# Rebalancing the FFN sub-blocks between plain and seven-product tiles, with new down-projection gap placement, earlier token-half sums and a different engine for one norm's accumulation

A Trainium2 kernel in Tile, reviewed for correctness before it was run.

## The reference

~~~python
import math
import jax, jax.numpy as jnp
from jax import lax
import numpy as np
D_MODEL = 1024
BATCH = 1
SEQ = 512
DEPTH = 2
CHUNK = 64
Q_BLOCK = 128
N_MIXERS = 2
N_RET_LAYERS = (DEPTH + 1) // 2
N_DIFF_LAYERS = DEPTH // 2
MIX_WIDTH = D_MODEL
MEM_LEN = 256
MEM_HEADS = 4
MEM_HEAD_DIM = 64
MEM_WIDTH = MEM_HEADS * MEM_HEAD_DIM
MAIN_WIDTH = MIX_WIDTH - MEM_WIDTH
RET_HEADS = 6
RET_V_DIM = MAIN_WIDTH // RET_HEADS
RET_QK_DIM = RET_V_DIM // 2
DIFF_HEADS = 6
DIFF_HEAD_DIM = MAIN_WIDTH // (2 * DIFF_HEADS)
DIFF_V_DIM = 2 * DIFF_HEAD_DIM
IN_WIDTH = 3 * MAIN_WIDTH + MEM_WIDTH
FFN_DIM = -(-8 * D_MODEL // (3 * 256)) * 256
EPS = 1e-6
kernel_name = 'hybrid_retention_diffattn_block'
def rms_norm(x, w):
    x32 = x.astype(jnp.float32)
    y = x32 * lax.rsqrt(jnp.mean(x32 * x32, axis=-1, keepdims=True) + EPS)
    return (y * w.astype(jnp.float32)).astype(x.dtype)
def retention(q, k, v):
    B, S, H, dk = q.shape
    dv = v.shape[-1]
    nc = S // CHUNK
    dt = q.dtype
    log_gamma = jnp.log(1.0 - 2.0 ** (-5.0 - jnp.arange(H, dtype=jnp.float32)))
    k = k * (dk ** -0.5)
    q = q.reshape(B, nc, CHUNK, H, dk)
    k = k.reshape(B, nc, CHUNK, H, dk)
    v = v.reshape(B, nc, CHUNK, H, dv)
    pos = jnp.arange(CHUNK, dtype=jnp.float32)
    d_in = jnp.exp(log_gamma[:, None, None] * jnp.abs(pos[:, None] - pos[None, :])).astype(dt)
    s_in = jnp.einsum('bnihd,bnjhd->bnhij', q, k) * d_in
    o_in = jnp.einsum('bnhij,bnjhe->bnihe', s_in, v)
    k_dec = jnp.exp(log_gamma[:, None] * (CHUNK - 1 - pos)[None, :]).astype(dt)
    kv = jnp.einsum('bnjhd,hj,bnjhe->bnhde', k, k_dec, v)
    chunk_dec = jnp.exp(log_gamma * CHUNK).astype(dt)[:, None, None]
    def step(state, kv_c):
        return state * chunk_dec + kv_c, state
    init = jnp.zeros((B, H, dk, dv), dtype=kv.dtype)
    _, prev = lax.scan(step, init, jnp.moveaxis(kv, 1, 0))
    prev = jnp.moveaxis(prev, 0, 1)
    q_dec = jnp.exp(log_gamma[:, None] * (pos + 1.0)[None, :]).astype(dt)
    o_x = jnp.einsum('bnihd,hi,bnhde->bnihe', q, q_dec, prev)
    return (o_in + o_x).reshape(B, S, H, dv)
def diff_attention(q, k, v, lam):
    B, S, H, _, d = q.shape
    nb = S // Q_BLOCK
    slopes = 2.0 ** (-8.0 * jnp.arange(1, H + 1, dtype=jnp.float32) / H)
    s_pos = jnp.arange(S)
    s_chunk = s_pos // CHUNK
    qb = jnp.moveaxis(q.reshape(B, nb, Q_BLOCK, H, 2, d), 1, 0)
    starts = jnp.arange(nb, dtype=jnp.int32) * Q_BLOCK
    scale = d ** -0.5
    def block(args):
        qblk, t0 = args
        t = t0 + jnp.arange(Q_BLOCK)
        sc = jnp.einsum('bihcd,bjhcd->bhcij', qblk, k).astype(jnp.float32) * scale
        dist = jnp.abs(t[:, None] - s_pos[None, :]).astype(jnp.float32)
        bias = -slopes[:, None, None] * dist[None]
        allowed = s_chunk[None, :] <= (t // CHUNK)[:, None]
        sc = jnp.where(allowed, sc + bias[None, :, None], -jnp.inf)
        p = jax.nn.softmax(sc, axis=-1)
        a = p[:, :, 0] - lam * p[:, :, 1]
        return jnp.einsum('bhij,bjhe->bihe', a.astype(v.dtype), v)
    o = lax.map(block, (qb, starts))
    return jnp.moveaxis(o, 0, 1).reshape(B, S, H, v.shape[-1])
def memory_attention(qc, mk, mv):
    sc = jnp.einsum('bshd,bmhd->bhsm', qc, mk).astype(jnp.float32) * (qc.shape[-1] ** -0.5)
    p = jax.nn.softmax(sc, axis=-1).astype(mv.dtype)
    return jnp.einsum('bhsm,bmhd->bshd', p, mv)
def setup_inputs(seed: int = 0) -> dict:
    key = jax.random.key(seed)
    ks = jax.random.split(key, 24)
    n = jax.random.normal
    f = jnp.float32
    def gain(k, shape):
        return 1.0 + 0.02 * n(k, shape, f)
    return {
        'x': n(ks[0], (BATCH, SEQ, D_MODEL), f),
        'mem': n(ks[1], (BATCH, MEM_LEN, D_MODEL), f),
        'attn_norm_w': gain(ks[2], (DEPTH, D_MODEL)),
        'w_in': n(ks[3], (DEPTH, D_MODEL, IN_WIDTH), f) * D_MODEL ** -0.5,
        'w_out': n(ks[4], (DEPTH, MIX_WIDTH, D_MODEL), f) * MIX_WIDTH ** -0.5,
        'mem_norm_w': gain(ks[5], (D_MODEL,)),
        'w_mem_kv': n(ks[6], (DEPTH, D_MODEL, 2 * MEM_WIDTH), f) * D_MODEL ** -0.5,
        'mem_q_norm_w': gain(ks[7], (DEPTH, MEM_HEAD_DIM)),
        'mem_k_norm_w': gain(ks[8], (DEPTH, MEM_HEAD_DIM)),
        'ret_gn_w': gain(ks[9], (N_RET_LAYERS, RET_HEADS, RET_V_DIM)),
        'diff_q_norm_w': gain(ks[10], (N_DIFF_LAYERS, DIFF_HEAD_DIM)),
        'diff_k_norm_w': gain(ks[11], (N_DIFF_LAYERS, DIFF_HEAD_DIM)),
        'diff_lambda_q1': 0.1 * n(ks[12], (N_DIFF_LAYERS, DIFF_HEAD_DIM), f),
        'diff_lambda_k1': 0.1 * n(ks[13], (N_DIFF_LAYERS, DIFF_HEAD_DIM), f),
        'diff_lambda_q2': 0.1 * n(ks[14], (N_DIFF_LAYERS, DIFF_HEAD_DIM), f),
        'diff_lambda_k2': 0.1 * n(ks[15], (N_DIFF_LAYERS, DIFF_HEAD_DIM), f),
        'diff_subln_w': gain(ks[16], (N_DIFF_LAYERS, DIFF_V_DIM)),
        'ffn_norm_w': gain(ks[17], (DEPTH, D_MODEL)),
        'w_gate_up': n(ks[18], (DEPTH, D_MODEL, 2 * FFN_DIM), f) * D_MODEL ** -0.5,
        'w_down': n(ks[19], (DEPTH, FFN_DIM, D_MODEL), f) * FFN_DIM ** -0.5,
    }
def reference(x, mem, attn_norm_w, w_in, w_out, mem_norm_w, w_mem_kv, mem_q_norm_w,
              mem_k_norm_w, ret_gn_w, diff_q_norm_w, diff_k_norm_w, diff_lambda_q1,
              diff_lambda_k1, diff_lambda_q2, diff_lambda_k2, diff_subln_w, ffn_norm_w,
              w_gate_up, w_down):
    B, S, _ = x.shape
    M = mem.shape[1]
    memn = rms_norm(mem, mem_norm_w)
    for layer in range(DEPTH):
        h = rms_norm(x, attn_norm_w[layer])
        u = h @ w_in[layer]
        j = layer // N_MIXERS
        if layer % N_MIXERS == 0:
            nqk = RET_HEADS * RET_QK_DIM
            q = u[..., :nqk].reshape(B, S, RET_HEADS, RET_QK_DIM)
            k = u[..., nqk:2 * nqk].reshape(B, S, RET_HEADS, RET_QK_DIM)
            v = u[..., 2 * nqk:2 * nqk + MAIN_WIDTH].reshape(B, S, RET_HEADS, RET_V_DIM)
            g = u[..., 2 * nqk + MAIN_WIDTH:3 * MAIN_WIDTH]
            o = rms_norm(retention(q, k, v), ret_gn_w[j])
            o_main = jax.nn.silu(g) * o.reshape(B, S, MAIN_WIDTH)
        else:
            q = u[..., :MAIN_WIDTH].reshape(B, S, DIFF_HEADS, 2, DIFF_HEAD_DIM)
            k = u[..., MAIN_WIDTH:2 * MAIN_WIDTH].reshape(B, S, DIFF_HEADS, 2, DIFF_HEAD_DIM)
            v = u[..., 2 * MAIN_WIDTH:3 * MAIN_WIDTH].reshape(B, S, DIFF_HEADS, DIFF_V_DIM)
            q = rms_norm(q, diff_q_norm_w[j])
            k = rms_norm(k, diff_k_norm_w[j])
            lambda_init = 0.8 - 0.6 * math.exp(-0.3 * layer)
            lq1 = diff_lambda_q1[j].astype(jnp.float32)
            lk1 = diff_lambda_k1[j].astype(jnp.float32)
            lq2 = diff_lambda_q2[j].astype(jnp.float32)
            lk2 = diff_lambda_k2[j].astype(jnp.float32)
            lam = jnp.exp(jnp.sum(lq1 * lk1)) - jnp.exp(jnp.sum(lq2 * lk2)) + lambda_init
            o = rms_norm(diff_attention(q, k, v, lam), diff_subln_w[j]) * (1.0 - lambda_init)
            o_main = o.reshape(B, S, MAIN_WIDTH)
        qc = rms_norm(u[..., 3 * MAIN_WIDTH:].reshape(B, S, MEM_HEADS, MEM_HEAD_DIM), mem_q_norm_w[layer])
        mkv = memn @ w_mem_kv[layer]
        mk = rms_norm(mkv[..., :MEM_WIDTH].reshape(B, M, MEM_HEADS, MEM_HEAD_DIM), mem_k_norm_w[layer])
        mv = mkv[..., MEM_WIDTH:].reshape(B, M, MEM_HEADS, MEM_HEAD_DIM)
        o_mem = memory_attention(qc, mk, mv).reshape(B, S, MEM_WIDTH)
        x = x + jnp.concatenate([o_main, o_mem], axis=-1) @ w_out[layer]
        h = rms_norm(x, ffn_norm_w[layer])
        gu = h @ w_gate_up[layer]
        x = x + (jax.nn.silu(gu[..., :FFN_DIM]) * gu[..., FFN_DIM:]) @ w_down[layer]
    return x
_drawn_inputs = setup_inputs
def setup_inputs(seed=0):
    import zlib
    import numpy as np
    out = dict(_drawn_inputs(seed))
    spreads = {}
    factors = {'mem_norm_w': 8.0,
     'mem_q_norm_w': 8.0,
     'mem_k_norm_w': 8.0,
     'ret_gn_w': 4.634,
     'diff_q_norm_w': 5.833,
     'diff_k_norm_w': 6.27,
     'diff_lambda_q2': 200.0,
     'diff_subln_w': 109.597,
     'ffn_norm_w': 2.803,
     'diff_lambda_q1': 2.959}
    for name, (base, spread) in spreads.items():
        noise = np.random.default_rng([zlib.crc32(name.encode()), seed]).standard_normal(out[name].shape)
        drawn = base * np.exp(spread * noise) if base else spread * noise
        out[name] = __import__('jax').numpy.asarray(drawn.astype(out[name].dtype))
    for name, factor in factors.items():
        out[name] = (out[name] * factor).astype(out[name].dtype)
    return out
~~~

## The kernel before

This version passed the check below.

Parts that the change does not touch are left out, as marked.

~~~python
import heapq
import math
from contextlib import ExitStack
import numpy as np
import concourse.bass as bass
import concourse.tile as tile
from concourse import mybir
from concourse._compat import with_exitstack
from concourse.masks import make_identity
F32 = mybir.dt.float32
F32R = mybir.dt.float32r
AF = mybir.ActivationFunctionType
ALU = mybir.AluOpType
AX = mybir.AxisListType
P = 128
D = 1024
T = 512
M = 256
KT = D // P
TT = T // P
DEPTH = 2
H = 6
HM = 4
DH = 64
MAIN = 768
FFN = 2816
NF = FFN // P
EPS = 1e-6
LAM_INIT = 0.8 - 0.6 * math.exp(-0.3)
HALF = (slice(0, 64), slice(64, 128))
SUBS = ((0, 3), (3, 10), (10, 15), (15, 22))
HT = T // 2
KH = KT // 2
CW = 1024
C_ATT, C_FFN, C_MEM = 0, 16, 32
C_MQ, C_MK, C_GN, C_DQ, C_DK, C_SUB, C_LAM = 40, 42, 44, 50, 51, 52, 53
NPAR = C_LAM + 4 * DH
def in_blocks(layer):
    r = lambda a, n: list(range(a, a + n))
    if layer == 0:
        out = [("v1", r(1280, 256) + r(2304, 256)), ("v0", r(768, 512))]
        for p in range(3):
            out += [(f"q{p}", r(p * P, P)), (f"k{p}", r(384 + p * P, P))]
        out += [(f"g{h}", r(1536 + h * P, P)) for h in range(H)]
    else:
        q0, q1, q2 = [(f"qk{p}", r(p * 256, 256) + r(768 + p * 256, 256)) for p in range(3)]
        v0, v1, qc = ("v0", r(1536, 512)), ("v1", r(2048, 256)), ("qc", r(2304, 256))
        out = [qc, v0, q0, q1, q2, v1]
    return out
KV_AT = (2, 0)
def chunk_specs():
    specs = []
    r = lambda a, n: list(range(a, a + n))
    for l in range(DEPTH):
        for j, (name, cols) in enumerate(in_blocks(l)):
            if j == KV_AT[l]:
                for i in range(4):
                    specs.append((("kv", l, i), "w_mem_kv", l, i * 256, 2, r(0, 512)))
            n = len(cols) // P
            for i in range(n):
                specs.append((("in", l, name, i), "w_in", l, i * (D // n), KT // n, cols))
        for d in range(KT):
            specs.append((("out", l, d), "w_out", l, 0, KT, r(d * P, P)))
        for s, (f0, f1) in enumerate(SUBS):
            for f in range(f0, f1):
                for u in range(2):
                    if s == 0:
                        specs.append((("gu", l, f, u), "w_gate_up", l, 0, KT, r(u * FFN + f * P, P)))
                    else:
                        both = r(f * P, P) + r(FFN + f * P, P)
                        specs.append((("st", l, f, u), "w_gate_up", l, u * KH * P, KH, both))
    for l in range(DEPTH):
        for s, (f0, f1) in enumerate(SUBS):
            for d in range(KT):
                for z, (a, b) in enumerate(pieces(s)):
                    specs.append((("down", l, s, d, z), "w_down", l, (f0 + a) * P, b - a, r(d * P, P)))
    return specs
def pieces(s):
    n = SUBS[s][1] - SUBS[s][0]
    return (0, (n + 1) // 2), ((n + 1) // 2, n)
def gaps(s):
    n = 3 * (SUBS[s][1] - SUBS[s][0])
    places = [[] for _ in range(n + 1)]
    for i, z in enumerate((d, z) for d in range(KT) for z in range(2)):
        places[1 + i * n // (2 * KT)].append(z)
    return places
def y_tag(s, i):
    return "qk" if s % 2 else "zo" if i < 3 else "tab" if s and i == 3 else "qk"
SPECS = chunk_specs()
INDEX = {s[0]: i for i, s in enumerate(SPECS)}
RING = INDEX["down", 0, 0, 0, 0]
NOUT = 4
DELAY = {("pe", "act"): 0.20, ("pe", "dve"): 0.20, ("act", "pe"): 0.23, ("act", "dve"): 0.14,
         ("act", "pool"): 0.17, ("dve", "pe"): 0.20, ("dve", "act"): 0.13, ("dve", "pool"): 0.16,
         ("dve", "dve"): 0.12, ("pool", "pe"): 0.20, ("pool", "dve"): 0.06, ("pool", "act"): 0.08}
EARLY = 0.1
BACKLOG = 4.0
LATER = 4.0
TURNS = ("wr", "wh", "wl")
def region(ap):
    step = ap.ap[0][0]
    lo = ap.offset % step
    return ap.tensor.name, lo, lo + 1 + sum(s * (n - 1) for s, n in ap.ap[1:])
def free_size(ap):
    n = 1
    for d in ap.shape[1:]:
        n *= d
    return n
class Weave:
    def __init__(self):
        self.n, self.q = 0, []
        self.clock = {"pe": 0.0, "dve": 0.0, "act": 0.0, "pool": 0.0, "dma": 0.0}
        self.written = {}
        self.slots, self.slot, self.seen = {}, {}, {}
        self.port = {"dve": [], "pool": []}
        self.last = self.cur = self.now = 0.0
    @property
    def t(self):
        return self.clock["pe"]
    def ready(self, *aps):
        return max([end + DELAY.get((by, "pe"), 2.0) for ap in aps for _, _, end, by in self.written[region(ap)[0]]])
    def add(self, gen, delay=0.2):
        heapq.heappush(self.q, (max(self.now, self.t) + delay, self.n, gen))
        self.n += 1
    def page(self, tag, bufs, name):
        slots = self.slots.setdefault(tag, [[0.0, "pe"] for _ in range(bufs)])
        self.slot[name] = old = slots[0] if tag in TURNS else min(slots)
        slots.append(slots.pop(0))
        self.written[name] = [(0, 1 << 20, *old)]
    def run(self, engine, us, outs, ins, port=False):
        start = self.clock[engine]
        banks = [self.seen.setdefault(region(ap)[0], {}) for ap in ins + outs if ap.tensor.name.startswith("ps_")]
        for z in banks:
            for by, end in z.items():
                if by != engine and "pe" not in (by, engine):
                    start = max(start, end + DELAY[by, engine])
        for ap in ins + outs:
            name, lo, hi = region(ap)
            for a, b, end, by in self.written.get(name, ()):
                if a < hi and lo < b:
                    start = max(start, end + (2.0 if by == "dma" else DELAY.get((by, engine), 0.0)))
        if port:
            other = self.port["pool" if engine == "dve" else "dve"]
            for a, b in other:
                if a < start + us and start < b:
                    start = b
            self.port[engine] = self.port[engine][-40:] + [(start, start + us)]
        end = self.clock[engine] = start + us
        for z in banks:
            z[engine] = end
        for ap in ins + outs:
            z = self.slot.get(ap.tensor.name)
            if z is not None and end > z[0]:
                z[:] = end, engine
        for ap in outs:
            name, lo, hi = region(ap)
            w = [z for z in self.written.get(name, ()) if z[0] < lo or z[1] > hi]
            self.written[name] = w + [(lo, hi, end, engine)]
        self.last = end
        self.cur = max(self.cur, end + 0.2)
    def backlog(self):
        return max(self.clock["dve"], self.clock["act"]) - max(self.now, self.t)
    def step(self):
        due, _, gen = heapq.heappop(self.q)
        self.now = max(self.now, self.t, due - EARLY)
        self.cur = 0.0
        try:
            delay = next(gen)
        except StopIteration:
            return
        due = max(self.now, self.cur) if delay is None else self.now + max(delay, EARLY + 0.1)
        heapq.heappush(self.q, (due, self.n, gen))
        self.n += 1
    def pump(self):
        self.now = self.t
        while self.q and self.q[0][0] <= self.t + EARLY:
            self.step()
    def until(self, cond):
        self.now = self.t
        for _ in range(100000):
# ... lines 181 to 216 left out
def body(ctx: ExitStack, tc: tile.TileContext, x_d, mem_d, w_d, par_d, dec_d, ali_d, out_d):
    nc = tc.nc
    const = ctx.enter_context(tc.tile_pool(name="const", bufs=1))
    sb = ctx.enter_context(tc.tile_pool(name="sb", bufs=1))
    ps = ctx.enter_context(tc.tile_pool(name="ps", bufs=1, space=bass.MemoryType.PSUM))
    W = Weave()
    V, A, G = Engine(W, "dve", nc.vector), Engine(W, "act", nc.scalar), Engine(W, "pool", nc.gpsimd)
    TE, DMA = Engine(W, "pe", nc.tensor), Engine(W, "dma", nc.sync)
# ... lines 225 to 228 left out
    def page(tag, shape, bufs, dt=F32):
        z = sb.tile(shape, dt, tag=tag, name=nm(tag), bufs=bufs)
        W.page(tag, bufs, region(z[:, 0:1])[0])
        return z
    CAP = {"wk": 13, "qk": 16, "zo": 6, "tab": 3, "ps": 8, "acc": 6, "o": 2}
# ... lines 234 to 270 left out
    def bank():
        b = ps.tile([P, 512], F32, tag="ps", name=nm("ps"), bufs=CAP["ps"])
# ... lines 273 to 279 left out
    ident = const.tile([P, P], F32, name="ident")
    make_identity(nc, ident)
    ones_r = const.tile([P, P], F32R, name="ones")
    ones = f(ones_r)
    nc.vector.memset(ones, 1.0)
    mhalf = const.tile([P, 16], F32, name="mhalf")
    nc.vector.memset(mhalf, -0.5)
    mv = const.tile([P, 2, HM, 2, DH], F32R, name="mv")
    mkY = [const.tile([P, 2, M], F32R, name=f"mkY{c}") for c in range(2)]
    mkL = [const.tile([P, 2, M], F32R, name=f"mkL{c}") for c in range(2)]
    xT = [const.tile([P, T], F32, name=f"xT{k}") for k in range(KT)]
    par = const.tile([P, NPAR], F32, name="par")
    der = const.tile([P, 8], F32, name="der")
# ... lines 293 to 387 left out
            wH, wL = [z[:, s.start % n_page:(s.stop - 1) % n_page + 1] for z in pages[s.start // n_page]]
            split_h(wH, raw[:, s])
            yield
            if key[1] == 1 and (key[0] == "in" or key[0] == "out" and key[2] <= NOUT):
                G.tensor_tensor(wL, raw[:, s], f(wH), op=ALU.subtract)
            else:
                split_l(wH, wL, raw[:, s])
        kk, w = SPECS[i][4], n // SPECS[i][4]
        staged[i] = [[pages[k * w // n_page][j][:, k * w % n_page:k * w % n_page + w] for k in range(kk)] for j in range(2)]
        load_chunk(i + 3)
    def chunk(*key, ahead=2):
        i = INDEX[key]
        for j in range(ahead + 1 if i > 2 else 2):
            begin(i + j)
        return staged.at(i)
    def xw_page():
        return page("xw", [P, T], 2 * KT, F32R)
    class Norm:
        pass
    def token_norm(srcs, ntok, out, bc=False, sq_sum=None, after=lambda: None):
        n = ntok // P
        if sq_sum is None:
            yield from take(tab=2)
            sq_sum = tab([P, T])
            A.activation(sq_sum, srcs[0], AF.Square)
            for src in srcs[1:]:
                sq = tab([P, T])
                A.activation(sq, src, AF.Square)
                yield
                G.tensor_tensor(sq_sum, sq_sum, sq, op=ALU.add)
            G.tensor_tensor(sq_sum[:, :ntok], sq_sum[:, :ntok], sq_sum[:, ntok:], op=ALU.add)
            give("tab", 1)
            after()
        W.cur = W.ready(sq_sum)
        yield
        yield from take(ps=1)
        pr = bank()
        for t in range(n):
            TE.matmul(pr[:, t:t + 1], lhsT=sq_sum[:, t * P:(t + 1) * P], rhs=ones[:, 0:1], start=True, stop=True)
        give("tab", 1)
        yield
        m, e, r = [page("r", [P, TT], 10)[:, :n] for _ in range(3)]
        V.tensor_scalar(m, pr[:, :n], 1.0 / D, EPS, op0=ALU.mult, op1=ALU.add)
        V.tensor_scalar(e, m, EPS, None, op0=ALU.mult)
        give("ps", 1)
        yield
        power(r, m, n)
        out.em, out.r = e, r
        if bc:
            yield from free_norm(out, out)
    def free_norm(nrm, out):
        while not hasattr(nrm, "r"):
            yield 0.5
        W.cur = W.ready(nrm.r)
        yield
        yield from take(wk=2)
        dH, dL = wk([P, T], F32R), wk([P, T], F32R)
        cols = [slice(t * P, (t + 1) * P) for t in range(TT)]
        for t, c in enumerate(cols):
            V.tensor_scalar(dH[:, c], ident, nrm.r[:, t:t + 1], None, op0=ALU.mult)
        for t, c in enumerate(cols):
            V.scalar_tensor_tensor(dL[:, c], ident, nrm.r[:, t:t + 1], f(dH[:, c]), op0=ALU.mult, op1=ALU.subtract)
        yield
        yield from take(ps=1, tab=1)
        pb = bank()
        TE.matmul(pb, lhsT=ones_r, rhs=dH, start=True, stop=False)
        TE.matmul(pb, lhsT=ones_r, rhs=dL, start=False, stop=True)
        give("wk", 2)
        yield
        bc = tab([P, T])
        A.activation(bc, pb, AF.Copy)
        out.bc = bc
        give("ps", 1)
    class NormX:
        def __init__(self, c, bc=False, later=0.0):
            self.c, self.bc, self.xw, self.nrm, self.sums, self.later = c, bc, Store(), Norm(), 0, later
        def add(self, k):
            W.add(self.tile(k))
        def tile(self, k):
            W.cur = W.ready(xT[k])
            yield
            h_, l_ = xw_page(), xw_page()
            yield from split((h_, l_, xT[k], col(self.c + k)))
            self.xw[k] = h_, l_
            while k > 0 and self.sums == 0:
                yield 0.3
            if self.later:
                yield self.later
            yield from take(tab=1)
            sq = tab([P, T])
            A.activation(sq, xT[k], AF.Square)
            if k == 0:
                self.sq_sum = sq
            else:
                yield
                G.tensor_tensor(self.sq_sum, self.sq_sum, sq, op=ALU.add)
                give("tab", 1)
            self.sums += 1
            if self.sums == KT:
                W.add(token_norm(None, T, self.nrm, self.bc, self.sq_sum), 0.0)
    def tok_block(layer, name, xw, evac, first=False):
        accs = []
        for i in range(4):
            wH, wL = chunk("in", layer, name, i)
            order = [(t, kk) for t in range(TT) for kk in range(2)]
            for t, kk in sorted(order, key=lambda z: z[1]) if first and i < 3 else order:
                if i == 0 and kk == 0:
                    accs.append(acc())
                k, ts = 2 * i + kk, slice(t * P, (t + 1) * P)
                xH, xL = xw.at(k)
                mm3(accs[t], (xH[:, ts], xL[:, ts]), (wH[kk], wL[kk]), k == 0, k == KT - 1, True)
                if k == KT - 1:
                    W.add(evac(t, accs[t]))
    def tok_block_half(layer, name, xw, evac):
        ws = [chunk("in", layer, name, i, ahead=2 - i) for i in range(2)]
        for t in range(TT):
            a = acc()
            ts = slice(t * P, (t + 1) * P)
            for k in range(KT):
                w = ws[k // 4]
                xH, xL = xw.at(k)
                mm3(a[:, :256], (xH[:, ts], xL[:, ts]), (w[0][k % 4], w[1][k % 4]), k == 0, k == KT - 1, True)
            W.add(evac(t, a[:, :256]))
    def feat_tile(a, w, acts, first=True, last=True, cols=slice(0, T)):
        for i, (k, store, key) in enumerate(acts):
            act = [z[:, cols] for z in store.at(key)]
            mm3(a[:, cols], (w[0][k], w[1][k]), act, first and i == 0, last and i == len(acts) - 1, True)
    def every(store, n):
        return [(k, store, k) for k in range(n)]
    def group_norm(src, em, groups, dst):
        by = lambda z: z.rearrange("p (g d) -> p g d", d=DH)
        ms, mt, q = small(groups), small(groups), small(groups)
        V.tensor_reduce(ms, by(dst), axis=AX.X, op=ALU.add)
        yield
        A.activation(mt, ms, AF.Identity, scale=1.0 / DH, bias=em)
        yield
        power(q, mt, groups)
        yield
        V.tensor_tensor(by(dst), by(src), q.unsqueeze(2).to_broadcast([P, groups, DH]), op=ALU.mult)
    def head_norm(z, po, em):
        A.activation(z, po.rearrange("p (t e) -> p t e", t=TT), AF.Square)
        yield
        ms, mt, q = small(TT), small(TT), small(TT)
        V.tensor_reduce(ms, z, axis=AX.X, op=ALU.add)
        V.scalar_tensor_tensor(mt, ms, 1.0 / P, em, op0=ALU.mult, op1=ALU.add)
        yield
        power(q, mt, TT)
        yield
        V.tensor_tensor(z, po.rearrange("p (t e) -> p t e", t=TT), q.unsqueeze(2).to_broadcast([P, TT, P]), op=ALU.mult)
    def mem_load(layer):
        if layer == 0:
            free["qk"] -= 8
            hs, ls = [[qk([P, 2, M]) for _ in range(4)] for _ in range(2)]
        else:
            hs, ls = [[page("v", [P, 3, M], 8, F32R) for _ in range(3)] for _ in range(2)]
        raws = [zo([P, 2, M]) for _ in range(4)]
        free["zo"] -= 4
        n = 2 if layer == 0 else 3
        wm = Store()
        srcs = [raws[k // 2][:, k % 2, :] for k in range(KT)]
        flat = [z.rearrange("p a m -> p (a m)") for z in raws]
        def prepare(kp):
            W.cur = W.ready(flat[kp])
            yield
            ks = (2 * kp, 2 * kp + 1)
            parts = [(hs[k // n][:, k % n, :], ls[k // n][:, k % n, :]) for k in ks]
            yield from split(*((*p, srcs[k], col(C_MEM + k)) for p, k in zip(parts, ks)))
            wm.update(zip(ks, parts))
        for kp in range(4):
            DMA.dma_start(raws[kp], mem_d[kp])
            W.add(prepare(kp))
        return wm, flat
    def mem_kv(layer, mem, mem_norm):
        wm, flat = mem
        need("ps", 2, "o")
        accs = [bank() for _ in range(2)]
        for i in range(4):
            wH, wL = chunk("kv", layer, i)
            for m in range(2):
                ms = slice(m * P, (m + 1) * P)
                for kk in range(2):
                    k = 2 * i + kk
                    mH, mL = wm.at(k)
                    mm3(accs[m], (mH[:, ms], mL[:, ms]), (wH[kk], wL[kk]), k == 0, k == KT - 1, True)
        if layer == 0:
            give("qk", 8)
        W.add(mem_side(layer, accs, flat, mem_norm))
    def mem_side(layer, accs, flat, nrm):
        parts = []
        for m in range(2):
            parts.append((mv[:, m, :, 0, :], mv[:, m, :, 1, :], accs[m][:, 256:512].rearrange("p (h d) -> p h d", h=HM)))
        yield from split(*parts)
        if layer == 0:
# ... lines 581 to 585 left out
        for m in range(2):
            mkn.append(wk([P, 256]))
            A.activation(mkn[m], accs[m][:, :256], AF.Square)
            yield
# ... lines 590 to 604 left out
    def qc_evac(layer, t, a, nrm, qcs, qn=None):
# ... lines 606 to 624 left out
        give("ps", 1)
        qcs[2].append(t)
    def qc_pages():
        return page("qc", [P, 2, T], 2, F32R), page("qc", [P, 2, T], 2, F32R), []
    def mem_attention(layer, qcs, mem_norm, opage, done, pages):
        def score(st, hp, tp):
# ... lines 631 to 638 left out
            for c in range(2):
                V.tensor_reduce(mn[c], scs[c].rearrange("p (a m) -> p a m", a=2), axis=AX.X, op=ALU.min)
                ends.append(W.last + 0.13)
            for c in range(2):
                W.cur = ends[c]
# ... lines 644 to 650 left out
        def attend(st, hp, c):
# ... lines 652 to 659 left out
            for m in range(2):
                tb = bank()
                for t in range(TT):
                    transpose(tb[:, t * P:(t + 1) * P], pts[t // 2][:, t % 2, m * P:(m + 1) * P])
                parts.append((wk([P, T], F32R), wk([P, T], F32R), tb, mem_norm.r[:, m:m + 1]))
            give("wk", 2)
            st["started"].add(c)
# ... lines 667 to 717 left out
    def retention_layer(layer, first, mem_norm):
# ... lines 719 to 785 left out
        def attend(h, res):
# ... lines 787 to 810 left out
            give("qk", 5)
            valued.append(h)
            if len(valued) == H:
                left.add((layer, 1))
# ... lines 815 to 878 left out
    def diff_layer(layer, xw, nrm, mem_norm):
# ... lines 880 to 891 left out
        def evac_qk(res, t, a, ready):
# ... lines 893 to 916 left out
            give("ps", 1)
            ready.append(t)
        def qk_proj(p):
            res, ready = [], []
            tok_block(layer, f"qk{p}", xw, lambda t, a: evac_qk(res, t, a, ready))
            W.add(lane(p, res, ready))
        def unit(h, a, qT, kT, st):
# ... lines 924 to 936 left out
            for c in range(2):
                rows = slice(c * DH, (c + 1) * DH)
                pair.append((scs[c][:, :n], [z[rows, ts] for z in qT], [z[rows, :n] for z in kT]))
            mm3_pair(pair)
            if a == TT - 1:
# ... lines 942 to 944 left out
            for c in range(2):
                V.tensor_tensor_reduce(pr[c], scs[c][:, :n], st["ali"][:, T - n:], scale=1.0, scalar=3.0e38,
                                       op0=ALU.add, op1=ALU.min, accum_out=mn[:, c:c + 1])
                ends.append(W.last + 0.13)
            give("ps", 2)
            if a == TT - 1:
# ... lines 951 to 969 left out
            for i in range(u + 1):
                pt = bank()
                w = 0
                for b in (2 * i, 2 * i + 1):
                    for t in (a - 1, a):
                        if b <= t:
                            transpose(pt[:, w:w + P], st["p"][t][:, b * P:(b + 1) * P])
                            w += P
                parts.append((pt, w))
            yield
            parts = [(wk([P, T], F32R)[:, :w], wk([P, T], F32R)[:, :w], pt[:, :w]) for pt, w in parts]
# ... lines 981 to 996 left out
            if a < TT - 1:
                return
            valued.append(h)
            if len(valued) == H:
                left.add((layer, 1))
# ... lines 1002 to 1032 left out
        def lane(p, res, ready):
# ... lines 1034 to 1036 left out
            for i in range(2):
                yield from take(tab=1)
                alis.append(tab([P, T]))
                DMA.dma_start(alis[i], ali_d[2 * p + i])
            W.cur = W.ready(alis[0])
            yield
            for i in range(2):
                st = {"ali": alis[i], "s0": page("s0", [P, TT], 6), "av": 0, "started": 0, "p": {}, "done": set(),
                      "pages": [[], []]}
                for a in range(TT):
# ... lines 1047 to 1050 left out
                    st["pages"][a // 2] += [wk([P, T]) for _ in range(pages)]
                    W.add(unit(2 * p + i, a, res[i], res[2 + i], st))
                    yield 0.5
            lanes.append(p)
        W.add(mem_attention(layer, qcs, mem_norm, lambda: zo([P, T], F32R), om, lambda: take(zo=2)))
        for name, _ in in_blocks(layer):
            if name == "v0":
                tok_block(layer, name, xw, lambda t, a: evac_v(0, t, a))
            elif name == "v1":
                tok_block_half(layer, name, xw, lambda t, a: evac_v(1, t, a))
            elif name == "qc":
                tok_block_half(layer, name, xw, lambda t, a: qc_evac(layer, t, a, nrm, qcs))
            else:
                qk_proj(int(name[2]))
        projected.append(True)
        return oT, om
    def add_x(d, a, cols=slice(0, T)):
        V.tensor_tensor(xT[d][:, cols], a[:, cols], xT[d][:, cols], op=ALU.add)
        give("ps", 1)
        give("acc", 1)
    def out_proj(layer, oT, om, early, norm):
        late = [(h, oT, h) for h in range(H) if h not in early]
        early = [(h, oT, h) for h in early] + [(H + i, om, i) for i in range(2)]
        ws, accs = [], []
        for d in range(NOUT):
            ws.append(chunk("out", layer, d, ahead=NOUT - d))
            accs.append(acc())
            feat_tile(accs[d], ws[d], early, True, False)
        for z in late:
            for d in range(NOUT):
                feat_tile(accs[d], ws[d], [z], False, z is late[-1])
                if z is late[-1]:
                    add_x(d, accs[d])
                    norm.add(d)
                    if d < 3:
                        begin(INDEX["out", layer, d] + NOUT + 1)
        for d in range(NOUT, KT):
            w = chunk("out", layer, d)
            a = acc()
            feat_tile(a, w, early + late)
            add_x(d, a)
            if d < 6:
                norm.add(d)
        for tag in ("qk", "zo"):
            free[tag] = CAP[tag]
        for d in range(6, KT):
            norm.add(d)
    def swiglu(accs, nrm, key, ys, eng):
        while not hasattr(nrm, "bc"):
            yield 0.5
        yield from take(wk=2)
        gu = [wk([P, T]), wk([P, T])]
        for u in range(2):
            V.tensor_tensor(gu[u], accs[u], nrm.bc, op=ALU.mult)
            if u == 0:
                half = W.last
            give("ps", 1)
            give("acc", 1)
        W.cur = half + 0.13
        yield
        A.activation(gu[0], gu[0], AF.Silu)
        yield
        eng.tensor_tensor(gu[1], gu[0], gu[1], op=ALU.mult)
        yield
        yH, yL = y_page(0, key), y_page(0, key)
        yield from split((yH, yL, gu[1]))
        give("wk", 2)
        ys[key] = yH, yL
    def token_halves(layer, norm, tb):
        room = []
        for tag, n, bufs in (("v", 3, 8), ("qc", KH, 2)):
            for z in [page(tag, [P, n, HT], bufs, F32R) for _ in range(bufs)]:
                room += [z[:, i, :] for i in range(n)]
        a, b = slice(0, HT), slice(HT, T)
        def sums(j):
            while KH + j not in norm.xw:
                yield 0.5
            x1, x2 = xT[j], xT[KH + j]
            w1, w2 = col(norm.c + j), col(norm.c + KH + j)
            yield from take(wk=3)
            z = [wk([P, T])[:, s] for _ in range(3) for s in (a, b)]
            A.activation(z[1], x1[:, b], AF.Copy, scale=w1)
            V.tensor_tensor(z[0], x1[:, a], x1[:, b], op=ALU.subtract)
            yield
            V.scalar_tensor_tensor(z[2], x2[:, b], w2, z[1], op0=ALU.mult, op1=ALU.subtract)
            V.scalar_tensor_tensor(z[3], x1[:, a], w1, z[2], op0=ALU.mult, op1=ALU.add)
            V.scalar_tensor_tensor(z[4], x2[:, a], w2, z[3], op0=ALU.mult, op1=ALU.subtract)
            parts = [(room.pop(), room.pop(), *src) for src in ((z[0], w1), (z[2],), (z[3], -1.0), (z[4], -1.0))]
            yield
            for part in parts:
                yield from split(part)
            give("wk", 3)
            tb[j] = [part[:2] for part in parts]
        for j in range(KH):
            W.add(sums(j), 0.0)
            yield 3.0
    def weight_ops(layer, order, ops, live):
        count, raws, sums = 0, {}, {}
        def pieces_in():
            for key in order:
                if key[0] == "down":
                    while len(raws) >= 3:
                        yield 0.3
                    yield from take(wk=1)
                    i = INDEX[key]
                    n = SPECS[i][4] * P
                    raws[key] = wk([P, T])[:, :n]
                    DMA.dma_start(raws[key], w_d[i][:, :n])
        W.add(pieces_in())
        def one(key, dH, dL, src, done):
            W.cur = max(W.ready(src), W.ready(dH) - 0.2)
            yield
            split_h(dH, src)
            yield
            split_l(dH, dL, src)
            n = dH.shape[1] // P
            ops[key] = [[z[:, k * P:(k + 1) * P] for k in range(n)] for z in (dH, dL)]
            done()
        def last(n, then):
            left_ = [n]
            def used():
                left_[0] -= 1
                if left_[0] == 0:
                    then()
            return used
        for key in order:
            while live[0] >= 6:
                yield 0.2
            live[0] += 1
            if key[0] == "down":
                while key not in raws:
                    yield 0.3
                src = raws[key]
                def done(key=key):
                    del raws[key]
                    give("wk", 1)
            else:
                _, _, fk, name = key
                i1, i2 = [INDEX["st", layer, fk, u] for u in range(2)]
                while i1 not in loaded or i2 not in loaded:
                    yield 0.3
                half = slice(0, T), slice(T, 2 * T)
                a11, a21, a12, a22 = [loaded[i][0][:, s] for i in (i1, i2) for s in half]
                if name == "a11":
                    used1 = last(2, lambda i=i1: load_chunk(i + 3))
                    used2 = last(3, lambda i=i2: load_chunk(i + 3))
                    src, done = a11, used1
                elif name == "s1":
                    W.cur = max(W.ready(a11), W.ready(a22))
                    yield
                    yield from take(wk=2)
                    s3, s1 = wk([P, T]), wk([P, T])
                    V.tensor_tensor(s1, a21, a22, op=ALU.add)
                    V.tensor_tensor(s3, a11, a21, op=ALU.add)
                    src, done = s1, last(2, lambda: give("wk", 1))
                    done1 = done
                elif name == "s2":
                    yield from take(wk=1)
                    src = s2 = wk([P, T])
                    V.tensor_tensor(s2, s1, a11, op=ALU.add)
                    done1()
                    used1()
                    done = done2 = last(2, lambda: give("wk", 1))
                elif name == "s4":
                    yield from take(wk=1)
                    src = wk([P, T])
                    V.tensor_tensor(src, s2, a12, op=ALU.add)
                    done2()
                    used2()
                    done = lambda: give("wk", 1)
                elif name == "s3":
                    src, done = s3, lambda: give("wk", 1)
                else:
                    src, done = (a12 if name == "a12" else a22), used2
            w = page(("wh", "wl")[count % 2], [P, CW], 3, F32R)
            count += 1
            n = src.shape[1]
            W.add(one(key, w[:, :n], w[:, T:T + n], src, done), 0.0)
            yield 0.1
    def gate_up_pair(layer, fk, norm, tb, ops, live, key, ys, fill):
        nrm = norm.nrm
        lo, hi = slice(0, HT), slice(HT, T)
        need("wk", 2)
        part = [wk([P, T]), wk([P, T])]
        st = {}
        def product(name, b, a, first, last):
            w = ops.at(("st", layer, fk, name))
            for j in range(KH):
                act = [z[:, HT * (b - 21):HT * (b - 20)] for z in norm.xw.at(KH + j)] if b in (21, 22) else \
                    [z[:, lo] for z in norm.xw.at(j)] if b == 11 else tb.at(j)[b]
                mm3(a[:, lo], (w[0][j], w[1][j]), act, first and j == 0, last and j == KH - 1, True, not first)
# ... lines 1242 to 1302 left out
    def ffn(layer, norm, finished):
        names = ("a11", "s1", None, "s2", "s4", None, "s3", "a12", None, "a22")
        order = []
        for s in range(1, len(SUBS) + 1):
            if s < len(SUBS):
                places = iter(gaps(s))
                for fk in range(*SUBS[s]):
                    for n_ in names:
                        order += [("st", layer, fk, n_)] if n_ else [("down", layer, s - 1, *p) for p in next(places)]
                order += [("down", layer, s - 1, *p) for p in next(places)]
            else:
                order += [("down", layer, s - 1, d, z) for d in range(KT) for z in range(2)]
        ops, live, tb, ys = Store(), [2], Store(), [Store() for _ in SUBS]
        W.add(token_halves(layer, norm, tb), 1.0)
        for i in range(*SUBS[0]):
            accs = [acc(), acc()]
            for u in range(2):
                w = chunk("gu", layer, i, u)
                if i == SUBS[0][1] - 1 and u == 1:
                    W.add(weight_ops(layer, order, ops, live), 0.0)
                feat_tile(accs[u], w, every(norm.xw, KT))
# ... lines 1324 to 1326 left out
        def down(s, d, z):
# ... lines 1328 to 1333 left out
            if z == 1:
                add_x(d, downs[d])
        for s in range(1, len(SUBS)):
            places = iter(gaps(s))
            def fill():
                for p in next(places):
                    down(s - 1, *p)
            for i, fk in enumerate(range(*SUBS[s])):
                gate_up_pair(layer, fk, norm, tb, ops, live, (s, i), ys[s], fill)
            fill()
        s = len(SUBS) - 1
        after = INDEX["st", layer, FFN // P - 1, 1] + 1
        for d in range(KT):
# ... lines 1347 to 1393 left out
    mem_norm = Norm()
    norms = [NormX(C_ATT, later=LATER), NormX(C_FFN, True), NormX(C_ATT + 8), NormX(C_FFN + 8, True)]
    outs = retention_layer(0, norms[0], mem_norm)
    out_proj(0, *outs, [0, 1, 2, 3], norms[1])
# ... lines 1398 to 1420 left out
def lay_out(inp):
# ... lines 1422 to 1432 left out
    for l in range(DEPTH):
        par[:, C_ATT + 8 * l:C_ATT + 8 * l + 8] = inp["attn_norm_w"][l].reshape(KT, P).T
        par[:, C_FFN + 8 * l:C_FFN + 8 * l + 8] = inp["ffn_norm_w"][l].reshape(KT, P).T
        par[:, C_MQ + l] = np.tile(inp["mem_q_norm_w"][l], 2)
        par[:, C_MK + l] = np.tile(inp["mem_k_norm_w"][l], 2)
    par[:, C_MEM:C_MEM + 8] = inp["mem_norm_w"].reshape(KT, P).T
    par[:, C_GN:C_GN + H] = inp["ret_gn_w"][0].T
    par[:, C_DQ] = np.tile(inp["diff_q_norm_w"][0], 2)
    par[:, C_DK] = np.tile(inp["diff_k_norm_w"][0], 2)
# ... lines 1442 to 1445 left out
def kernel(**inputs):
# ... lines 1447 to 1452 left out
    aps = [nc.dram_tensor(k, a.shape, F32, kind="ExternalInput").ap() for k, a in arrays.items()]
    out = nc.dram_tensor("out_t", (KT, P, T), F32, kind="ExternalOutput").ap()
# ... lines 1455 to 1460 left out
~~~

## The change

The FFN's 22 feature tiles are regrouped from 3/7/5/7 to 2/8/4/8, so one more tile pair per layer takes the cheaper seven-product gate/up path and the gated activations fill their pages exactly. The down-projection pieces of the previous group are placed slightly earlier in the gaps of the current group. The token-half sums start almost together, since the seven-product path now begins sooner. The first norm's sum of squares moves from the Pool engine to the Vector engine.

~~~diff
--- before.py
+++ after.py
@@ -27,9 +27,9 @@
 NF = FFN // P
 EPS = 1e-6
 LAM_INIT = 0.8 - 0.6 * math.exp(-0.3)
 HALF = (slice(0, 64), slice(64, 128))
-SUBS = ((0, 3), (3, 10), (10, 15), (15, 22))
+SUBS = ((0, 2), (2, 10), (10, 14), (14, 22))
 HT = T // 2
 KH = KT // 2
 CW = 1024
 C_ATT, C_FFN, C_MEM = 0, 16, 32
@@ -81,9 +81,9 @@
 def gaps(s):
     n = 3 * (SUBS[s][1] - SUBS[s][0])
     places = [[] for _ in range(n + 1)]
     for i, z in enumerate((d, z) for d in range(KT) for z in range(2)):
-        places[1 + i * n // (2 * KT)].append(z)
+        places[min(n, 1 + i * (n - 1) // (2 * KT))].append(z)
     return places
 def y_tag(s, i):
     return "qk" if s % 2 else "zo" if i < 3 else "tab" if s and i == 3 else "qk"
 SPECS = chunk_specs()
@@ -479,9 +479,9 @@
             if k == 0:
                 self.sq_sum = sq
             else:
                 yield
-                G.tensor_tensor(self.sq_sum, self.sq_sum, sq, op=ALU.add)
+                (V if self.later else G).tensor_tensor(self.sq_sum, self.sq_sum, sq, op=ALU.add)
                 give("tab", 1)
             self.sums += 1
             if self.sums == KT:
                 W.add(token_norm(None, T, self.nrm, self.bc, self.sq_sum), 0.0)
@@ -1142,9 +1142,9 @@
             give("wk", 3)
             tb[j] = [part[:2] for part in parts]
         for j in range(KH):
             W.add(sums(j), 0.0)
-            yield 3.0
+            yield 0.4
     def weight_ops(layer, order, ops, live):
         count, raws, sums = 0, {}, {}
         def pieces_in():
             for key in order:
~~~

## The check

The check is the build for the chip, then a run in the instruction-level simulator with its race detector on. The run must end, and the outputs must be finite and agree with the reference within bounds. The ways it can end:

A. it passes
B. a data race: two accesses to the same memory (SBUF, PSUM or DRAM) that nothing orders, a PSUM bank conflict among them
C. a semaphore race: a wait that different increments can meet, or an increment or clear that is not ordered with a wait and can change what the wait sees
D. deadlock or hang: instructions wait on each other for ever, whether the build finds the cycle, the simulator stops, or the run times out
E. NaN or inf turns up in an output or on the way
F. wrong values: finite, but they differ from the reference by more than the check allows
G. a read of memory that was never written or still holds another tile's data, or an access out of bounds
H. the build refuses the kernel: no space, an operand or instruction that the hardware rules do not allow, or a check of the builder such as low-precision accumulation
I. the chip stops the program with an error

## The review, before the run

**Page capacity of the gated activations (highest risk).** `y_tag` sends odd groups to "qk". Groups 1 and 3 now have 8 tiles with two pages each, so 16 pages against `"qk": 16`. Group 0 uses 4 "zo" pages. Group 2 uses 6 "zo" pages (`"zo": 6`) plus 2 "tab" pages for `i == 3`. With the page held by `nrm.bc`, that makes 3 of `"tab": 3`. The old split peaked at 14 + 2 = 16 "qk" pages, so the peak is unchanged.

**Reuse of those pages.** Group 3 rewrites the "qk" slots of group 1. All `down(1, ...)` are emitted in the gaps of group 2 and its closing `fill()`, before any pair of group 3. Group 2's "zo" pages likewise follow `down(0, ...)`. What remains is a "qk" user of the next layer that starts before `down(3, ...)` ends, as there is no spare slot now. `mem_load(1)` uses "v" and "zo", and the q/k projections come later, so none is visible.

**Gap placement.** `min(n, 1 + i * (n - 1) // 16)` gives a last index of 22 for n = 24 and 11 for n = 12, inside the n + 1 lists. Place 0 stays empty and the first piece is still at place 1. `order` in `ffn` and `fill` both use `gaps(s)`, so the weight queue and its consumers agree. Pieces come in (d, z) order, so at most one down accumulator is open, as before. Some stay open across two gaps, which also happened with n = 21.

**Chunk table.** Per layer, 4 "gu" and 40 "st" chunks replace 6 and 38; the total stays 44. `pieces` gives widths of 1, 4 and 2 tiles. The widest is 512 columns, which fits `wk([P, T])` and the `T` offset in the `CW` page. `after` still names tile 21.

**Weight pages.** `live` starts at 2 for the last "gu" chunk and is capped at 6. Tags alternate, so each of "wh" and "wl" holds at most 3. Production and consumption follow one order.

**Work pages with the 0.4 spacing.** Four `sums` may now ask for 3 each, 12 of 13. Each takes its three together and returns them after splits that are not seen to wait for another resource. When the main stream is stuck, roughly 3 `raws`, one or two weight sums and 2 `part` pages stay held, which leaves at least 6. `free_norm` needs 2 and `sums` needs 3, so both can proceed. `room` has 8·3 + 2·4 = 32 halves for 4·4·2 = 32 pops, in any interleaving.

**Sums against in-place xT updates.** `add_x` overwrites `xT`, which `sums` reads. The first down piece comes at the second gap of the first pair. The product for `s1` before it should need `tb.at(j)` for every j, so every read is emitted first.

**Broadcast norm.** Group 0 now holds 4 accumulators instead of all 6, so the first pair can start before `nrm.bc` exists. `swiglu` polls for it. `down(0, ...)` at gap 1 needs group 0's activations, and hence `bc`. `acc` is capped at 6 of 8 banks, so `token_norm` and `free_norm` still get a bank. The omitted part of `gate_up_pair` deserves the least trust, should it use `nrm.bc` unguarded. Two plain tiles are 96 full-width matmuls, which should outlast the norm chain.

**Vector accumulation.** Only `norms[0]` has `later`. Both inputs are SBUF fp32 starting at partition 0, so the Trainium skill's page "VectorE: DVE Perf Modes" gives no quadrant hazard. `sums` is raised only after the add is emitted, and Tile orders the in-place chain.

**Numerics.** One more tile in 22 uses the seven-product form with the same high/low split. The error hardly moves.

A 77%, B 2%, C 1%, D 8%, E 1%, F 3%, G 2%, H 5%, I 1%

Forecast: A.

## The result

The version deadlocked.

~~~text
DeadlockException: Deadlock detected!
Tile wk_524_2210 (needed by I-2243, InstTensorScalarPtr from kernel.py::214) is waiting for a slot of tag 'wk' of pool 'sb' (bufs=13); all of that tag's slots are held by wk_505_2178, wk_507_2180, wk_508_2181, wk_509_2182, wk_513_2191, wk_515_2193, wk_516_2194, wk_517_2195, wk_520_2206, wk_522_2208, wk_523_2209, wk_526_2219, wk_527_2220.
Tile wr_535_2271 (needed by I-2272, InstDMACopy from kernel.py::214) is waiting for a slot of tag 'wr' of pool 'sb' (bufs=3); all of that tag's slots are held by wr_483_2106, wr_487_2134, wr_532_2234.
If the tiles on a line above must be live at the same time, raise bufs= for their tag or give some of them another tag.
  line 1455, in kernel: with tile.TileContext(nc) as tc, tc.manual_schedule():
~~~

## The repair

A later version passed the same check. Against the failing version:

~~~diff
--- before.py
+++ after.py
@@ -22,19 +22,19 @@
 H = 6
 HM = 4
 DH = 64
 MAIN = 768
 FFN = 2816
 NF = FFN // P
 EPS = 1e-6
 LAM_INIT = 0.8 - 0.6 * math.exp(-0.3)
 HALF = (slice(0, 64), slice(64, 128))
-SUBS = ((0, 2), (2, 10), (10, 14), (14, 22))
+SUBS = ((0, 3), (3, 10), (10, 15), (15, 22))
 HT = T // 2
 KH = KT // 2
 CW = 1024
 C_ATT, C_FFN, C_MEM = 0, 16, 32
 C_MQ, C_MK, C_GN, C_DQ, C_DK, C_SUB, C_LAM = 40, 42, 44, 50, 51, 52, 53
 NPAR = C_LAM + 4 * DH
 def in_blocks(layer):
     r = lambda a, n: list(range(a, a + n))
     if layer == 0:
@@ -76,32 +76,33 @@
                     specs.append((("down", l, s, d, z), "w_down", l, (f0 + a) * P, b - a, r(d * P, P)))
     return specs
 def pieces(s):
     n = SUBS[s][1] - SUBS[s][0]
     return (0, (n + 1) // 2), ((n + 1) // 2, n)
 def gaps(s):
     n = 3 * (SUBS[s][1] - SUBS[s][0])
     places = [[] for _ in range(n + 1)]
     for i, z in enumerate((d, z) for d in range(KT) for z in range(2)):
-        places[min(n, 1 + i * (n - 1) // (2 * KT))].append(z)
+        places[1 + i * n // (2 * KT)].append(z)
     return places
 def y_tag(s, i):
     return "qk" if s % 2 else "zo" if i < 3 else "tab" if s and i == 3 else "qk"
 SPECS = chunk_specs()
 INDEX = {s[0]: i for i, s in enumerate(SPECS)}
 RING = INDEX["down", 0, 0, 0, 0]
 NOUT = 4
 DELAY = {("pe", "act"): 0.20, ("pe", "dve"): 0.20, ("act", "pe"): 0.23, ("act", "dve"): 0.14,
          ("act", "pool"): 0.17, ("dve", "pe"): 0.20, ("dve", "act"): 0.13, ("dve", "pool"): 0.16,
          ("dve", "dve"): 0.12, ("pool", "pe"): 0.20, ("pool", "dve"): 0.06, ("pool", "act"): 0.08}
 EARLY = 0.1
 BACKLOG = 4.0
 LATER = 4.0
+AHEAD = 1
 TURNS = ("wr", "wh", "wl")
 def region(ap):
     step = ap.ap[0][0]
     lo = ap.offset % step
     return ap.tensor.name, lo, lo + 1 + sum(s * (n - 1) for s, n in ap.ap[1:])
 def free_size(ap):
     n = 1
     for d in ap.shape[1:]:
         n *= d
@@ -216,18 +217,19 @@
 @with_exitstack
 def body(ctx: ExitStack, tc: tile.TileContext, x_d, mem_d, w_d, par_d, dec_d, ali_d, out_d):
     nc = tc.nc
     const = ctx.enter_context(tc.tile_pool(name="const", bufs=1))
     sb = ctx.enter_context(tc.tile_pool(name="sb", bufs=1))
     ps = ctx.enter_context(tc.tile_pool(name="ps", bufs=1, space=bass.MemoryType.PSUM))
     W = Weave()
     V, A, G = Engine(W, "dve", nc.vector), Engine(W, "act", nc.scalar), Engine(W, "pool", nc.gpsimd)
     TE, DMA = Engine(W, "pe", nc.tensor), Engine(W, "dma", nc.sync)
+    ADD = Engine(W, "dma", nc.gpsimd)
     uid = [0]
     def nm(s):
         uid[0] += 1
         return f"{s}_{uid[0]}"
     def page(tag, shape, bufs, dt=F32):
         z = sb.tile(shape, dt, tag=tag, name=nm(tag), bufs=bufs)
         W.page(tag, bufs, region(z[:, 0:1])[0])
         return z
     CAP = {"wk": 13, "qk": 16, "zo": 6, "tab": 3, "ps": 8, "acc": 6, "o": 2}
@@ -1122,35 +1124,49 @@
             for z in [page(tag, [P, n, HT], bufs, F32R) for _ in range(bufs)]:
                 room += [z[:, i, :] for i in range(n)]
         a, b = slice(0, HT), slice(HT, T)
         def sums(j):
             while KH + j not in norm.xw:
                 yield 0.5
             x1, x2 = xT[j], xT[KH + j]
             w1, w2 = col(norm.c + j), col(norm.c + KH + j)
             yield from take(wk=3)
-            z = [wk([P, T])[:, s] for _ in range(3) for s in (a, b)]
+            z = [w[:, s] for w in [wk([P, T]) for _ in range(3)] for s in (a, b)]
             A.activation(z[1], x1[:, b], AF.Copy, scale=w1)
             V.tensor_tensor(z[0], x1[:, a], x1[:, b], op=ALU.subtract)
             yield
             V.scalar_tensor_tensor(z[2], x2[:, b], w2, z[1], op0=ALU.mult, op1=ALU.subtract)
             V.scalar_tensor_tensor(z[3], x1[:, a], w1, z[2], op0=ALU.mult, op1=ALU.add)
             V.scalar_tensor_tensor(z[4], x2[:, a], w2, z[3], op0=ALU.mult, op1=ALU.subtract)
             parts = [(room.pop(), room.pop(), *src) for src in ((z[0], w1), (z[2],), (z[3], -1.0), (z[4], -1.0))]
             yield
             for part in parts:
                 yield from split(part)
             give("wk", 3)
             tb[j] = [part[:2] for part in parts]
         for j in range(KH):
             W.add(sums(j), 0.0)
-            yield 0.4
-    def weight_ops(layer, order, ops, live):
+            yield 3.0
+    def sums_in(layer, first):
+        for fk in range(SUBS[0][1], NF):
+            while len(first) >= AHEAD:
+                yield 0.3
+            yield from take(wk=2)
+            i1, i2 = [INDEX["st", layer, fk, u] for u in range(2)]
+            s1, s3 = wk([P, T]), wk([P, T])
+            DMA.dma_start(s1, w_d[i1][:, T:2 * T])
+            DMA.dma_start(s3, w_d[i1][:, :T])
+            W.cur = W.ready(s3)
+            yield
+            ADD.dma_start(s1, w_d[i2][:, T:2 * T], accum_op=ALU.add)
+            ADD.dma_start(s3, w_d[i1][:, T:2 * T], accum_op=ALU.add)
+            first[fk] = s1, s3
+    def weight_ops(layer, order, ops, live, first):
         count, raws, sums = 0, {}, {}
         def pieces_in():
             for key in order:
                 if key[0] == "down":
                     while len(raws) >= 3:
                         yield 0.3
                     yield from take(wk=1)
                     i = INDEX[key]
                     n = SPECS[i][4] * P
@@ -1190,24 +1206,21 @@
                 while i1 not in loaded or i2 not in loaded:
                     yield 0.3
                 half = slice(0, T), slice(T, 2 * T)
                 a11, a21, a12, a22 = [loaded[i][0][:, s] for i in (i1, i2) for s in half]
                 if name == "a11":
                     used1 = last(2, lambda i=i1: load_chunk(i + 3))
                     used2 = last(3, lambda i=i2: load_chunk(i + 3))
                     src, done = a11, used1
                 elif name == "s1":
-                    W.cur = max(W.ready(a11), W.ready(a22))
-                    yield
-                    yield from take(wk=2)
-                    s3, s1 = wk([P, T]), wk([P, T])
-                    V.tensor_tensor(s1, a21, a22, op=ALU.add)
-                    V.tensor_tensor(s3, a11, a21, op=ALU.add)
+                    while fk not in first:
+                        yield 0.2
+                    s1, s3 = first.pop(fk)
                     src, done = s1, last(2, lambda: give("wk", 1))
                     done1 = done
                 elif name == "s2":
                     yield from take(wk=1)
                     src = s2 = wk([P, T])
                     V.tensor_tensor(s2, s1, a11, op=ALU.add)
                     done1()
                     used1()
                     done = done2 = last(2, lambda: give("wk", 1))
@@ -1306,26 +1319,27 @@
         for s in range(1, len(SUBS) + 1):
             if s < len(SUBS):
                 places = iter(gaps(s))
                 for fk in range(*SUBS[s]):
                     for n_ in names:
                         order += [("st", layer, fk, n_)] if n_ else [("down", layer, s - 1, *p) for p in next(places)]
                 order += [("down", layer, s - 1, *p) for p in next(places)]
             else:
                 order += [("down", layer, s - 1, d, z) for d in range(KT) for z in range(2)]
-        ops, live, tb, ys = Store(), [2], Store(), [Store() for _ in SUBS]
+        ops, live, tb, ys, first = Store(), [2], Store(), [Store() for _ in SUBS], {}
+        W.add(sums_in(layer, first), 10.0)
         W.add(token_halves(layer, norm, tb), 1.0)
         for i in range(*SUBS[0]):
             accs = [acc(), acc()]
             for u in range(2):
                 w = chunk("gu", layer, i, u)
                 if i == SUBS[0][1] - 1 and u == 1:
-                    W.add(weight_ops(layer, order, ops, live), 0.0)
+                    W.add(weight_ops(layer, order, ops, live, first), 0.0)
                 feat_tile(accs[u], w, every(norm.xw, KT))
             W.add(swiglu(accs, norm.nrm, i, ys[0], V))
         live[0] -= 2
         downs = {}
         def down(s, d, z):
             if z == 0:
                 downs[d] = acc()
             a, b = pieces(s)[z]
             w = ops.at(("down", layer, s, d, z))
~~~

## Which parts matter

Each of these was run through the same check:

- only the part of the repair at lines 31 to 31 (from `SUBS = ((0, 2), (2, 10), (10, 14), (14, 22))`) of the failing version: deadlocked, as before
- only the part of the repair at lines 85 to 99 (from `places[min(n, 1 + i * (n - 1) // (2 * KT))].append(z)`) of the failing version: deadlocked, as before
- only the part of the repair at lines 225 to 225 (from `uid = [0]`) of the failing version: deadlocked, as before
- the repair without its part at lines 31 to 31 (from `SUBS = ((0, 2), (2, 10), (10, 14), (14, 22))`) of the failing version: passed the check
- the repair without its part at lines 1199 to 1204 (from `W.cur = max(W.ready(a11), W.ready(a22))`) of the failing version: passed the check

## Why

**The fault.** The pages that `sums` asks for and the pages it makes do not agree. It books `yield from take(wk=3)`, then runs:

`z = [wk([P, T])[:, s] for _ in range(3) for s in (a, b)]`

The call `wk([P, T])` is the element of a double comprehension, so it runs 3 × 2 = 6 times. Six tiles are made, one half of each is taken, and `z[5]` is never written. At the end, `give("wk", 3)` returns three. Five slots are therefore written on a booking of three.

This line was already in the passing version, where the instances of `sums` were started 3.0 apart. The change to `yield 0.4` lets all four overlap. By the booking they cost 12 of 13.

**The arithmetic of the message.** The tile numbers fall into four runs of six, each in the order `z[0]` to `z[5]`:

- 505–510: 505, 507, 508, 509 held. 506 is `z[1]`, done once `z[2]` is computed. 510 is never written.
- 513–518: 513, 515, 516, 517 held, with the same pattern.
- 520–525: 520, 522, 523 held. 524, `z[4]`, is the waiter.
- 526–531: 526 and 527 held, which are `z[0]` and `z[1]`.

That gives 4 + 4 + 3 + 2 = 13 holders, and `z[4]` of the third instance is the fourteenth tile. Its writer is `V.scalar_tensor_tensor(z[4], ...)`, which fits the reported InstTensorScalarPtr.

**Who waits for whom.** The first two instances have written `z[0]` to `z[4]`. The fourth has written only `z[0]` and `z[1]`. Then I-2243, on Vector, asks for a slot.

Page 523 is `z[3]`, which I-2243 itself reads. Pages 520 and 522 are split, in the order of the code, after it. Page 527 needs the fourth instance's `z[2]` instruction. That instruction also runs on Vector, and it comes after I-2243, because `z[2]` of that instance is not yet a holder. Page 526 is split later still in the code.

The eight pages of the first two instances need their splits. Since those pages are still held, at least one reader of each must stand behind a stuck instruction. The engines of `split` are not printed, so which reader it is stays open.

I-2272, waiting for a "wr" page, has the higher number and reads as a consequence. The readers of the three held "wr" pages are not identified.

**The repair.** The rewritten line, `z = [w[:, s] for w in [wk([P, T]) for _ in range(3)] for s in (a, b)]`, makes three tiles and takes both halves of each; the last half, `z[5]`, stays unused. Four instances then really cost 12, as booked, so by the arithmetic this should be the cure. Going back to `yield 3.0` only restores the spacing under which the miscount did not show. Neither was run alone. The smallest repair the arithmetic supports is the `z` line by itself (not run).

**What is unrelated.** Reverting only `SUBS`, only the gap formula (with the constant `AHEAD` added, unused there), or adding only the `ADD` engine still deadlocked. The repair without the `SUBS` part passed, so the 2/8/4/8 split is not at fault. The repair without its part at `s1` also passed. The move of the square sum to Vector stays in the passing version. Whether `sums_in`, which books and makes two pages, plays any part was not tested alone.

## On a chip

The build stops on this, so no program reaches a chip. If the same waits were emitted, Vector would wait at I-2243 for a slot that is not freed while it waits, and the Trainium skill's page "Debugging Trainium Hangs" lists an unsatisfiable set of waits among the causes of a hang; no run on a chip is shown.

## The review in hindsight

The step that went wrong is "Four `sums` may now ask for 3 each, 12 of 13. Each takes its three together". The review looked in the right place, the 0.4 spacing against the "wk" budget. It took the number in `take(wk=3)` as the number of pages made and did not check the allocation on the next printed line.

Counting calls in `z = [wk([P, T])[:, s] for _ in range(3) for s in (a, b)]` gives six tiles, five of them written by the printed instructions. That comes to 20 for four instances, and 14 wanted at once in the interleaving that the message shows, against 13 slots. The printed body of `sums` was enough for this.

The review gave D 8% and forecast A. It placed least trust in a possible unguarded `nrm.bc` in `gate_up_pair`, which played no part. Its finding that the new groups are consistent agrees with the run in which the repair kept the 2/8/4/8 split and passed; that run had the old gap formula, so it does not test the new one.

## What to carry to other kernels

Where a kernel keeps its own page budget, compare each booking with the number of allocator calls actually executed, and watch for an allocator inside a nested comprehension. A miscount can pass while its users run apart, so recount real tiles whenever a change to a delay makes them overlap. In a slot deadlock, line up the numbers of the held tiles: runs and gaps in them can show which code made each and which tile was one too many.
